# A change to a kernel

A Trainium2 kernel in raw Bass. Each change is traced through the code before it is run; then its result is given, and at the end why.

## The inputs

From the reference program:

~~~python
D_MODEL = 1024
BATCH = 1
SEQ = 512
DEPTH = 2
N_MIXERS = 2
D_FF = 2816
EPS = 1e-6
A_HEADS = 4
A_DK = 128
A_DV = 256
A_QK = A_HEADS * A_DK
A_V = A_HEADS * A_DV
A_CONV = 4
A_CHUNK = 64
A_PROJ = 2 * A_QK + 2 * A_V + 2 * A_HEADS
B_HEADS = 4
B_DH = 128
B_DV = 2 * B_DH
B_QK = B_HEADS * 2 * B_DH
B_V = B_HEADS * B_DV
B_PROJ = 2 * B_QK + B_V
ROPE_THETA = 500000.0
ROPE_DIM = B_DH // 4
Q_BLOCK = 128
N_A = (DEPTH + 1) // 2
N_B = DEPTH // 2
kernel_name = "hybrid_mlstm_diffattn_macaron_adaln"
_drawn_inputs = setup_inputs
def setup_inputs(seed: int = 0) -> dict:
    key = jax.random.key(seed)
    ks = jax.random.split(key, 24)
    f32 = jnp.float32
    def nrm(k, shape, scale):
        return jax.random.normal(k, shape, f32) * scale
    x = nrm(ks[0], (BATCH, SEQ, D_MODEL), 1.0)
    c = nrm(ks[1], (BATCH, D_MODEL), 1.0)
    offs = jax.random.randint(ks[2], (BATCH, 1), 0, 1024, dtype=jnp.int32)
    positions = (offs + jnp.arange(SEQ, dtype=jnp.int32)[None, :]).astype(jnp.int32)
    ada_w = nrm(ks[3], (DEPTH, D_MODEL, 9 * D_MODEL), 0.3 * D_MODEL ** -0.5)
    ada_base = jnp.zeros((DEPTH, 3, 3, D_MODEL), f32).at[:, :, 2, :].set(1.0)
    ada_b = (ada_base + nrm(ks[4], (DEPTH, 3, 3, D_MODEL), 0.02)).reshape(DEPTH, 9 * D_MODEL)
    norm_g = 1.0 + nrm(ks[5], (DEPTH, 3, D_MODEL), 0.02)
    ffn_w13 = nrm(ks[6], (DEPTH, 2, D_MODEL, 2 * D_FF), D_MODEL ** -0.5)
    ffn_w2 = nrm(ks[7], (DEPTH, 2, D_FF, D_MODEL), D_FF ** -0.5)
    a_w_in = nrm(ks[8], (N_A, D_MODEL, A_PROJ), D_MODEL ** -0.5)
    a_conv_w = nrm(ks[9], (N_A, A_CONV, 2 * A_QK), A_CONV ** -0.5)
    a_conv_b = nrm(ks[10], (N_A, 2 * A_QK), 0.02)
    i_bias = nrm(ks[11], (N_A, A_HEADS), 0.1)
    f_bias = jnp.linspace(3.0, 6.0, A_HEADS, dtype=f32)[None, :] + nrm(ks[12], (N_A, A_HEADS), 0.1)
    a_b_if = jnp.concatenate([i_bias, f_bias], axis=-1)
    a_norm_g = 1.0 + nrm(ks[13], (N_A, A_V), 0.02)
    a_w_out = nrm(ks[14], (N_A, A_V, D_MODEL), A_V ** -0.5)
    b_w_in = nrm(ks[15], (N_B, D_MODEL, B_PROJ), D_MODEL ** -0.5)
    b_lam = nrm(ks[16], (N_B, 4, B_DH), 0.1)
    b_norm_g = 1.0 + nrm(ks[17], (N_B, B_DV), 0.02)
    b_w_out = nrm(ks[18], (N_B, B_V, D_MODEL), B_V ** -0.5)
    final_g = 1.0 + nrm(ks[19], (D_MODEL,), 0.02)
    return {"x": x, "c": c, "positions": positions, "ada_w": ada_w, "ada_b": ada_b,
            "norm_g": norm_g, "ffn_w13": ffn_w13, "ffn_w2": ffn_w2,
            "a_w_in": a_w_in, "a_conv_w": a_conv_w, "a_conv_b": a_conv_b, "a_b_if": a_b_if,
            "a_norm_g": a_norm_g, "a_w_out": a_w_out,
            "b_w_in": b_w_in, "b_lam": b_lam, "b_norm_g": b_norm_g, "b_w_out": b_w_out,
            "final_g": final_g}
def setup_inputs(seed=0):
    import zlib
    import numpy as np
    out = dict(_drawn_inputs(seed))
    spreads = {}
    factors = {'a_conv_b': 8.0, 'a_norm_g': 12.773, 'b_norm_g': 23.937, 'final_g': 7.907}
    for name, (base, spread) in spreads.items():
        noise = np.random.default_rng([zlib.crc32(name.encode()), seed]).standard_normal(out[name].shape)
        drawn = base * np.exp(spread * noise) if base else spread * noise
        out[name] = __import__('jax').numpy.asarray(drawn.astype(out[name].dtype))
    for name, factor in factors.items():
        out[name] = (out[name] * factor).astype(out[name].dtype)
    return out
~~~

## The kernel

This version passes the check below. Parts that the changes do not touch are left out, as marked.

~~~python
import math
from contextlib import ExitStack
import numpy as np
import concourse.bass as bass
from concourse import mybir
F32 = mybir.dt.float32
F32R = mybir.dt.float32r
I32 = mybir.dt.int32
ALU = mybir.AluOpType
ACT = mybir.ActivationFunctionType
AX = mybir.AxisListType
P = 128
D = 1024
S = 512
# ... lines 15 to 17 left out
ST = S // P
HEADS = 4
DK = 128
DV = 256
# ... lines 22 to 25 left out
ROPE_DIM = DK // 4
# ... lines 27 to 112 left out
    for _ in range(4):
# ... lines 114 to 118 left out
def build_trunk(nc, x_rows, x_cols, c_row, cols, gate_bias, rope_rows, positions, ada, w13, w2, wa, wb, out):
    ctx = ExitStack()
    with ctx:
        def sem(name):
            return ctx.enter_context(nc.semaphore(name))
        top = [(nc.sbuf_base + 63) // 64 * 64]
        def at(name, shape, dt, offset):
            return nc.alloc_sbuf_tensor_at(name, shape, dt, offset=offset)
# ... lines 127 to 134 left out
        arena_home = top[0]
# ... lines 136 to 143 left out
        sq_home = top[0]
# ... lines 145 to 148 left out
        ada_region = top[0]
        ada_raw = [place(f"ada_raw{i}", [P, 1024])[:, :] for i in range(2)] + raw[RAWS:]
        cond = place("cond", [P, D])
        region = top[0]
        g_hi = place("g_hi", [P, FT, S], F32R)
        g_lo = place("g_lo", [P, FT, S], F32R)
        region_end = top[0]
# ... lines 156 to 187 left out
        zero = at("zero", [P, S], F32R, sq_home)
        assert top[0] <= nc.sbuf_usable_end, (top[0], nc.sbuf_usable_end)
        def carve(parts, start, end):
            made = []
            for name, shape in parts:
                made.append(at(name, shape, F32, start))
                start += int(np.prod(shape[1:])) * 4
            assert start <= end, (parts, start - end)
            return made
        early_ada, x_tok, raw2, raw3 = carve(
            [("early_ada", [P, KT, EARLY, 1024]), ("x_tok", [P, ST, D]), ("raw2", [P, 1024]), ("raw3", [P, 1024])],
            region, region_end)
        early_raw = (raw2, raw3)
        soon, = carve([("soon", [P, 2, 8, 512])], region_end - 32768, region_end)
        fifth_hi, fifth_lo = [at(f"fifth_{n}", [P, 1024], F32R, region + 65536 + 4096 * i)
                              for i, n in enumerate(("hi", "lo"))]
        ada_early = carve([("ada_early0", [P, 1024]), ("ada_early1", [P, 1024])], region_end - 8192, region_end)
        T1, T3, T2, T4 = range(4)
        t_home = ((x_home + 8192, x_home + 12288), (sq_home, sq_home + 4096), (x_home, x_home + 4096),
                  (ada_region, ada_region + 4096))
# ... lines 208 to 213 stand in the diff
            region, region_end)
        a_ws = (a_ws0, a_ws1)
        rows = at("rows", [HEADS, 8, S], F32, region + 3 * 16384)
        row_copy = nc.dram_tensor("row_copy", (2, HEADS, S), F32, kind="Internal").ap()
        WT_OFF = (0, 512, 896, 1152)
        a_wt = carve([("a_wt0", [P, 1280]), ("a_wt1", [P, 1280])], ada_region, region)
# ... lines 220 to 230 stand in the diff
            [(name, [ROPE_DIM, S]) for name in ("b_cos", "b_sin", "trig_a", "trig_b")],
            arena_home + 16384, arena_home + 24576)
        pos_i = at("pos_i", [ROPE_DIM, S], I32, shared_home)
        acc = ctx.enter_context(nc.psum_tensor("acc", [P, 4, S], F32))
        outp = ctx.enter_context(nc.psum_tensor("outp", [P, 2, S], F32))
        stats = ctx.enter_context(nc.psum_tensor("stats", [P, 2, S], F32))
        stat, aux = stats[:, 0, :], stats[:, 1, :]
        cond_bank = outp[:, :, :].rearrange("p a s -> p (a s)")
# ... lines 239 to 241 left out
        unit_done = sem("unit_done")
        half_done = sem("half_done")
        acc_free = [sem(f"acc_free{i}") for i in range(4)]
        out_free = [sem(f"out_free{i}") for i in range(2)]
# ... lines 246 to 304 left out
        a_qk_ready = sem("a_qk_ready")
        f_arg_ready = sem("f_arg_ready")
        f_log_ready = sem("f_log_ready")
        m_rows_ready = sem("m_rows_ready")
        em_row_ready = sem("em_row_ready")
        u_turned = sem("u_turned")
        u_col_ready = sem("u_col_ready")
# ... lines 312 to 317 stand in the diff
        av_done = sem("av_done")
        weights_summed = sem("weights_summed")
        den_done = sem("den_done")
        den_read = sem("den_read")
        a_o_ready = sem("a_o_ready")
        gated_ready = sem("gated_ready")
# ... lines 324 to 328 left out
        a_inv_spread = sem("a_inv_spread")
        a_factor_ready = sem("a_factor_ready")
        trig_arg = sem("trig_arg")
        trig_ready = sem("trig_ready")
        rope_done = sem("rope_done")
        s_done = sem("s_done")
# ... lines 335 to 340 stand in the diff
        v_tile_done = sem("v_tile_done")
        b_sq_ready = sem("b_sq_ready")
        b_pair_ready = sem("b_pair_ready")
        b_ss_done = sem("b_ss_done")
        b_std_ready = sem("b_std_ready")
        b_inv_ready = sem("b_inv_ready")
# ... lines 347 to 352 left out
        def read_out(eng, T, n):
            eng.wait_ge(acc_free[n % 4], T[n % 4] + n // 4 + 1)
# ... lines 355 to 404 left out
        def _(sp):
# ... lines 406 to 432 left out
            def ffn_fast(p):
# ... lines 434 to 475 left out
                sp.wait_ge(unit_done, W)
                sp.dma_start(x[:, :, :], x_copy if p else x_cols).then_inc(x_loaded, 16)
                if p == 2:
                    sp.wait_ge(product_made, FAST_BEFORE[p] + FAST[p])
                    sp.dma_start(pos_i[:, :], positions.broadcast_to([ROPE_DIM, S])).then_inc(pos_loaded, 16)
# ... lines 481 to 524 left out
        def _(pool):
# ... lines 526 to 537 left out
            def first_low(u):
# ... lines 539 to 541 left out
                pool.tensor_tensor(lo[:, :], src[:, :], hi[:, :].bitcast(F32), ALU.subtract).then_inc(lo_ready, 1)
# ... lines 543 to 564 left out
        def _(pe):
            def three(bank, a_hi, a_lo, b_hi, b_lo, start, stop, onto=False):
                pe.matmul(bank, a_hi, b_hi, start=start, stop=False, skip_group_check=onto)
                pe.matmul(bank, a_hi, b_lo, start=False, stop=False, skip_group_check=onto)
                return pe.matmul(bank, a_lo, b_hi, start=False, stop=stop, skip_group_check=onto)
            def block_of(s, n):
                return w_hi[s][:, n * P:(n + 1) * P], w_lo[s][:, n * P:(n + 1) * P]
            def take_acc(T, n):
                if T[n % 4] + n // 4:
                    pe.wait_ge(acc_free[n % 4], T[n % 4] + n // 4)
            def unit(base, more, bank):
# ... lines 576 to 580 left out
                last.then_inc(unit_done, 1)
            def first_group(U, T, n):
                def product(s, k, half):
# ... lines 584 to 586 left out
                    if half == 1 and k == KT - 1:
                        last.then_inc(unit_done, 1)
# ... lines 589 to 610 left out
            def out_product(U, T, q, s, k, early=()):
# ... lines 612 to 617 left out
                if k == KT - 1:
                    last.then_inc(unit_done, 1)
# ... lines 620 to 625 left out
            def v_half(U, T, first):
                for m in range(4):
# ... lines 628 to 630 left out
                    for tt in range(ST):
# ... lines 632 to 635 left out
                        if m == 3 and tt < ST - 1:
                            last.then_inc(v_tile_done, 1)
                    last.then_inc(unit_done, 1)
# ... lines 639 to 660 left out
            def opening_group():
                def product(s, k):
# ... lines 663 to 667 left out
                    if k == KT - 1:
                        last.then_inc(unit_done, 1)
# ... lines 670 to 697 left out
                for s in range(2):
                    pe.matmul(acc[:, s, :], block_of(s, k)[0], h_lo[:, k, :], start=False, stop=True)\
                      .then_inc(unit_done, 1)
                for s in range(2, 4):
                    product(s, k)
            def seven_products(p, j, more=0):
# ... lines 704 to 723 left out
                if j == 1:
                    for k in range(4):
                        pe.wait_ge(acc_free[k], T[k] + PLAIN[p] // 2)
# ... lines 727 to 733 left out
                term(up[:, 1, 0:H2], 0, 1, *factor(T3, 2), True).then_inc(unit_done, 1)
# ... lines 735 to 737 left out
                term(gate[:, 0, 0:H2], 1, 0, *block_of_h(1, 0), False).then_inc(unit_done, 1)
# ... lines 739 to 741 left out
                term(up[:, 0, 0:H2], 2, 0, *factor(T4, 4), False).then_inc(unit_done, 1)
                lows(3)
                pe.wait_ge(tap_done, first + 3)
                term(gate[:, 1, 0:H2], 3, 0, *block_of_h(1, 1), False).then_inc(unit_done, 1)
            def ffn(p):
# ... lines 747 to 751 left out
                for i in range(PLAIN[p] // 2 - 1):
                    for k in range(4):
                        pe.wait_ge(acc_free[k], T[k] + 1 + i)
# ... lines 755 to 760 left out
                def out_tile(j, bank, t, use, more=0, hold=False, between=lambda m: None):
                    pe.wait_ge(out_free[bank], O_FFN[p][bank] + 1 + use + more)
                    for m in range(4):
# ... lines 764 to 770 left out
                        if not hold:
                            last.then_inc(unit_done, 1)
# ... lines 773 to 790 left out
            def out_projection(U, T, O, n, early=()):
                for half in range(2):
                    t = tok(half)
                    for s in range(4, 8):
                        if half and s < 6:
                            pe.wait_ge(out_free[s - 4], O[s - 4] + 1)
# ... lines 797 to 806 left out
                        last.then_inc(unit_done if half else half_done, 1)
            def mixer_a():
                U, T = U_A, T_A
                def gate_unit():
# ... lines 811 to 815 left out
                    last.then_inc(unit_done, 1)
# ... lines 817 to 839 left out
                def mix(h, between=()):
# ... lines 841 to 846 left out
                    pe.wait_ge(out_free[0], O_A[0] + h + 1)
                    pe.wait_ge(out_free[1], O_A[1] + h + 1)
                    for j in range(ST):
# ... lines 850 to 853 left out
                        for d in range(2):
                            c0 = h * DV + d * P
# ... lines 856 to 912 left out
            def mixer_b():
# ... lines 914 to 916 left out
                def chunk(c):
# ... lines 918 to 922 left out
                    for k in range(KT):
# ... lines 924 to 926 left out
                        if c == 15 and k % 2:
                            last.then_inc(unit_done, 1)
                    if c < 15:
                        last.then_inc(v_part_done, 1)
                def scores(n):
                    h, i = divmod(n, ST)
                    if i == 0:
                        pe.wait_ge(rope_done, 4 * h + 4)
                    for c in range(2):
                        take_acc(T, 4 * (2 + n) + 2 + c)
                        pe.matmul(acc[:, 2 + c, 0:(i + 1) * P], b_qk[:, 2 * h + c, i * P:(i + 1) * P],
                                  b_qk[:, 8 + 2 * h + c, 0:(i + 1) * P], start=True, stop=True)\
                          .then_inc(s_done, 1)
                def turn(n):
                    h, i = divmod(n, ST)
                    pe.wait_ge(p_ready, n + 1)
                    pe.wait_ge(out_free[n % 2], O_B[n % 2] + n // 2 + 1)
                    for j in range(i + 1):
                        last = pe.transpose(outp[:, n % 2, j * P:(j + 1) * P],
                                            b_p[n % 2][:, 0, j * P:(j + 1) * P], ident[:, :])
                    last.then_inc(turned, 1)
                def mix(h):
                    for j in range(2):
                        pe.wait_ge(out_free[j], O_B[j] + 1 + 2 * h + 2)
                    if h % 2 == 0:
                        for tt in range(ST):
                            read_out(pe, T, 4 + tt if h == 0 else 4 * (8 + tt // 2) + tt % 2)
                    if 1 <= h <= 2:
                        pe.wait_ge(b_o_ready, h)
                        pe.wait_ge(b_std_ready, h)
# ... lines 957 to 965 stand in the diff
                    if h < 2:
                        pe.matmul(stat[:, :], ones[:, :], b_qk[:, 2 * h, :], start=True, stop=True)\
                          .then_inc(b_ss_done, 1)
                        return
                    for j in range(ST):
                        last = pe.matmul(stat[:, ST * h + j:ST * h + j + 1],
                                         b_qk[:, 2 * h, j * P:(j + 1) * P], ones[:, 0:1], start=True, stop=True)
                    last.then_inc(b_ss_done, 1)
                def spread_inverse(h):
                    pe.wait_ge(b_inv_ready, h - 1)
                    pe.wait_ge(b_factor_ready, h)
                    pe.matmul(aux[:, :], ones[:, :], b_qk[:, 8 + 2 * h, :], start=True, stop=True)\
# ... lines 978 to 1035 left out
        def _(act):
            def high_part(base, more=0, n=1024):
                if 2 <= base < 4:
                    act.wait_ge(early_raw_loaded[base - 2], 16)
                elif base < 2:
                    act.wait_ge(raw_loaded[base], 16)
                else:
                    act.wait_ge(raw_loaded[base % RAWS], 16 * loads(base) + (16 // RAWS) * more)
                    if base > 4:
                        act.wait_ge(unit_done, base + more - SLOTS + 1)
                    else:
                        act.wait_ge(x_turned, KT)
                src = early_raw[base - 2] if 2 <= base < 4 else raw[base % RAWS]
                dst = fifth_hi if base == 4 else w_hi[base % SLOTS]
                act.activation(dst[:, 0:n], src[:, 0:n], ACT.Copy).then_inc(hi_ready, 1)
            def split_high(q, k, t=slice(0, S), bias=None, dst=None):
                act.wait_ge(src_ready, q + 1)
                if bias is None:
                    ins = act.activation(h_hi[:, k, t] if dst is None else dst, buf[k % 2][:, t], ACT.Copy)
                else:
                    ins = act.activation(h_hi[:, k, t], modulated_home(q, k)[:, t], ACT.Identity,
                                         bias=bias[:, k:k + 1])
                ins.then_inc(act_hi_ready, 1)
# ... lines 1059 to 1088 left out
            def gate_of(p, f):
                u, j, F = U_FFN[p] + 2 * f, f % 2, FT * p + f
                act.wait_ge(unit_done, u + 1)
                if F >= 2:
                    act.wait_ge(g_lo_ready, F - 1)
                act.activation(buf[j][:, :], acc[:, 2 * j, :], ACT.Silu).then_inc(acc_free[2 * j], 1)
            def product_high(p, f):
                j = f % 2
                act.wait_ge(acc_free[2 * j + 1], T_FFN[p][2 * j + 1] + f // 2 + 1)
                act.activation(g_hi[:, f, :], buf[j][:, :], ACT.Copy).then_inc(g_hi_ready, 1)
            def fast_pairs(p):
# ... lines 1100 to 1112 left out
                def factor_high(j, n):
# ... lines 1114 to 1117 left out
                    act.wait_ge(unit_done, B + FAST_SLOTS * j + n - SLOTS + 1)
                    act.activation(slot(w_hi[(B + n) % SLOTS], n), two_factors(p, j, n), ACT.Copy).then_inc(hi_ready, 1)
                def tap(j, n):
# ... lines 1121 to 1123 left out
                    act.activation(dst, gate[:, 1, 0:H2], ACT.Copy).then_inc(tap_done, 1)
                def keep_shared(j):
                    act.wait_ge(unit_done, B + FAST_SLOTS * j + 1)
                    if j >= 2:
                        act.wait_ge(product_made, F + j - 1)
                    act.activation(shared[j % 2][:, :], fast_banks(j)[1][:, 1, 0:H2], ACT.Copy).then_inc(shared_kept, 1)
                def fast_gate(j):
                    act.wait_ge(unit_done, B + FAST_SLOTS * (j + 1))
# ... lines 1132 to 1134 left out
                def fast_high(j):
                    act.wait_ge(product_made, F + j + 1)
                    act.activation(g_hi[:, PLAIN[p] + j, :], buf[j % 2][:, :], ACT.Copy).then_inc(g_hi_ready, 1)
# ... lines 1138 to 1205 left out
            def ffn(p):
# ... lines 1207 to 1219 left out
                def out_tile(o, more=0):
                    for m in range(4):
                        high_part(W + 4 * (o + 1) + m, 8 * more, W2_SPLIT[m] * P)
                    act.wait_ge(out_free[o % 2], O_FFN[p][o % 2] + 1 + o // 2 + 1 + more)
# ... lines 1224 to 1226 left out
                def last_tile(half):
                    bank = 1 - half
                    act.wait_ge(out_free[bank], O_FFN[p][bank] + 1 + KT // 2 + half)
# ... lines 1230 to 1236 left out
            def out_projection(U, T, O, r):
# ... lines 1238 to 1241 left out
                def last_tile(o, half):
                    if half and o < 6:
                        act.wait_ge(out_free[o - 4], O[o - 4] + 2)
# ... lines 1245 to 1250 left out
            def mixer_a():
# ... lines 1252 to 1263 left out
                def o_gate(t):
                    act.wait_ge(unit_done, U + 17 + t + 1)
                    act.activation(a_o[:, t, :], stat[:, :], ACT.Tanh, scale=0.5).then_inc(a_o_ready, 1)
                def decays(h):
# ... lines 1268 to 1270 left out
                    for j in range(ST):
                        u = u_col[:, 4 * j + h:4 * j + h + 1]
                        o = WT_OFF[j]
                        ins = act.activation(a_wt[h % 2][:, o:o + P], buf[h % 2][:, j * P:(j + 1) * P],
                                             ACT.Exp, bias=u)
                        if j < ST - 1:
                            ins = act.activation(a_wt[h % 2][:, o + P:o + S - j * P],
                                                 neg_m[:, h, (j + 1) * P:S], ACT.Exp, bias=u)
                    ins.then_inc(decay_ready, 1)
                def head_square(h):
                    for d in range(2):
                        act.wait_ge(out_free[d], O_A[d] + 1 + h + 1)
                    act.activation(a_qk[:, h:h + 5:4, :], a_h[:, 2 * h:2 * h + 2, :], ACT.Square)\
                       .then_inc(a_sq_ready, 1)
                def head_root(h, n, bank):
                    act.wait_ge(a_ss_done, h + n)
                    cs = slice(ST * h, ST * (h + n))
                    act.activation(head_std[:, cs], bank[:, cs], ACT.Sqrt, bias=eps[:, 0:1], scale=1.0 / DV)\
                       .then_inc(a_std_ready, n)
                def keep_factor(h, bank):
                    act.wait_ge(a_inv_spread, h + 1)
                    act.activation(exp_m[:, h, :], bank, ACT.Copy).then_inc(a_factor_ready, 1)
# ... lines 1293 to 1323 left out
                high_part(U + 28)
# ... lines 1325 to 1336 left out
            def v_evac(U, dst, half, before):
                for m in range(3):
                    high_part(U + m + 4)
                for tt in range(2):
                    act.wait_ge(v_tile_done, before + tt + 1)
                    act.activation(dst[:, tt, half * 512:half * 512 + 512], acc[:, tt, :], ACT.Copy)\
                       .then_inc(acc_free[tt], 1)
                high_part(U + 7)
            def mixer_b():
                U, T = U_B, T_B
                def keep_qk(t, bank):
                    act.activation(b_qk[:, QK_TILE[t], :], acc[:, bank, :], ACT.Copy,
                                   scale=DK ** -0.5 if QK_TILE[t] < 8 else 1.0).then_inc(acc_free[bank], 1)
                act.wait_ge(trig_arg, 2)
                act.activation(b_cos[:, :], b_cos[:, :], ACT.Sin).then_inc(trig_ready, 1)
                act.activation(b_sin[:, :], b_sin[:, :], ACT.Sin).then_inc(trig_ready, 1)
                for t in range(4):
# ... lines 1354 to 1360 stand in the diff
                        keep_qk(4 + c, c % 2)
                        high_part(U + 12 + c)
# ... lines 1363 to 1372 stand in the diff
                    if n >= 2:
                        act.wait_ge(turned, n - 1)
                        act.wait_ge(p_ready, n - 1)
                    for c in range(2):
                        act.activation(b_p[n % 2][:, c, 0:(i + 1) * P], acc[:, 2 + c, 0:(i + 1) * P], ACT.Exp,
                                       bias=neg_max[:, n % 2, c:c + 1], accum_out=row_sum[:, n % 2, c:c + 1])\
                           .then_inc(acc_free[2 + c], 1)
                def keep_turned(n):
                    h, i = divmod(n, ST)
# ... lines 1382 to 1390 stand in the diff
                       .then_inc(b_sq_ready, 1)
                def head_root(h):
                    act.wait_ge(b_ss_done, h + 1)
                    if h < 2:
                        act.activation(b_qk[:, 9 + 2 * h, :], stat[:, :], ACT.Sqrt, bias=eps[:, 0:1], scale=1.0 / DV)\
                           .then_inc(b_std_ready, 1)
                        return
                    cs = slice(ST * h, ST * h + ST)
                    act.activation(head_std[:, cs], stat[:, cs], ACT.Sqrt, bias=eps[:, 0:1], scale=1.0 / DV)\
                       .then_inc(b_std_ready, 1)
                def keep_factor(h):
                    act.wait_ge(b_inv_spread, h - 1)
                    act.activation(b_qk[:, 9 + 2 * h, :], aux[:, :], ACT.Copy).then_inc(b_factor_ready, 1)
                for n in range(4 * HEADS):
# ... lines 1405 to 1407 left out
                    if n == 15:
                        split_high(Q_B_OUT + 1, 1)
                        high_part(U + 26)
                    exps(n)
                    if n == 14:
                        high_part(U + 24)
                        high_part(U + 25)
                        act.wait_ge(unit_done, U + 24)
# ... lines 1416 to 1443 left out
            act.activation(cond[:, :], cond_bank, ACT.Copy).then_inc(cond_ready, 1)
# ... lines 1445 to 1451 left out
            def keep_x(k):
                act.wait_ge(x_turned, k + 2)
                act.activation(x[:, k:k + 2, :], acc[:, k % 4:k % 4 + 2, :], ACT.Copy).then_inc(x_kept_act, 1)
# ... lines 1455 to 1512 left out
        def _(dve):
            chain = [0]
            def link(ins):
                chain[0] += 1
                ins.then_inc(dve_step, 1)
# ... lines 1518 to 1520 left out
            def low_part(base, more=0, n=1024):
                dve.wait_ge(hi_ready, base + more + 1)
                s = base % SLOTS
                dve.tensor_tensor(w_lo[s][:, 0:n], raw[base % RAWS][:, 0:n],
                                  w_hi[s][:, 0:n].bitcast(F32), ALU.subtract).then_inc(lo_ready, 1)
            def lows(q, bias, make, t=slice(0, S), last_two=False):
                def low(k):
                    dve.wait_ge(act_hi_ready, q + k + 1)
                    hi = h_hi[:, k, t].bitcast(F32)
                    if bias is None:
                        ins = dve.tensor_tensor(h_lo[:, k, t], buf[k % 2][:, t], hi, ALU.subtract)
                    else:
                        ins = dve.scalar_tensor_tensor(out=h_lo[:, k, t], in0=modulated_home(q, k)[:, t],
                                                       scalar=bias[:, k:k + 1], in1=hi,
                                                       op0=ALU.add, op1=ALU.subtract)
                    ins.then_inc(act_lo_ready, 1)
# ... lines 1537 to 1560 left out
            def norm(n, U, update=None, add=None, mixer=False):
# ... lines 1562 to 1566 left out
                if mixer:
                    dve.tensor_tensor(shift_gap[:, :], ada_v[:, 3 * n, KT // 2:KT], ada_v[:, 3 * n, 0:KT // 2],
                                      ALU.subtract).then_inc(gap_ready, 1)
# ... lines 1570 to 1628 left out
            def take_residual(o, bank, free, t, dyn=None):
                xs = x[:, o, t] if dyn is None else x[:, bass.ds(dyn, 1), :].rearrange("p a s -> p (a s)")
                g = gate_col[:, o:o + 1] if dyn is None else gate_col[:, bass.ds(dyn, 1)]
                dve.scalar_tensor_tensor(out=xs, in0=bank, scalar=g, in1=xs, op0=ALU.mult, op1=ALU.add)\
                   .then_inc(free, 1)
# ... lines 1634 to 1665 left out
            def product(p, f):
                j, F = f % 2, FT * p + f
                dve.wait_ge(unit_done, U_FFN[p] + 2 * f + 2)
                dve.wait_ge(acc_free[2 * j], T_FFN[p][2 * j] + f // 2 + 1)
                dve.tensor_tensor(buf[j][:, :], buf[j][:, :], acc[:, 2 * j + 1, :], ALU.mult)\
                   .then_inc(acc_free[2 * j + 1], 1)
# ... lines 1672 to 1675 left out
            def fast_pairs(p):
# ... lines 1677 to 1688 left out
                def right_sums_soon():
# ... lines 1690 to 1693 left out
                    for k in range(KT // 2):
                        ins = dve.scalar_tensor_tensor(out=mod[:, k, tok(1)], in0=mod[:, KT // 2 + k, tok(1)],
                                                       scalar=shift_gap[:, k:k + 1], in1=mod[:, k, tok(1)],
                                                       op0=ALU.add, op1=ALU.subtract)
                    ins.then_inc(t_summed, 1)
                    dve.wait_ge(t_summed, 4 * p + 2)
                    for k in range(KT // 2):
                        row = KT // 2 + k
                        ins = dve.scalar_tensor_tensor(out=mod[:, row, tok(1)], in0=mod[:, row, tok(1)],
                                                       scalar=shift[:, row:row + 1], in1=mod[:, k, tok(0)],
                                                       op0=ALU.add, op1=ALU.add)
                    ins.then_inc(t_summed, 1)
                def last_right_sum():
                    dve.wait_ge(t_summed, 4 * p + 3)
                    dve.wait_ge(block_whole, KT // 2 * uses_soon(p))
                    dve.tensor_tensor(right_sum(T4), right_sum(T2), right_sum(T4), ALU.subtract).then_inc(t_summed, 1)
                def right_low(i):
# ... lines 1711 to 1713 left out
                    if t == T2:
                        ins = dve.scalar_tensor_tensor(out=t_lo[t][:, :, :], in0=right_sum(t), scalar=-1.0, in1=hi,
                                                       op0=ALU.mult, op1=ALU.subtract)
                    else:
                        ins = dve.tensor_tensor(t_lo[t][:, :, :], right_sum(t), hi, ALU.subtract)
                    ins.then_inc(t_lo_ready, 1)
# ... lines 1720 to 1830 left out
            def ffn(p):
# ... lines 1832 to 1854 left out
                else:
                    dve.wait_ge(cond_ready, 3 if p else 2)
                    for o in range(KT - 2):
# ... lines 1858 to 1861 left out
                        dve.wait_ge(unit_done, W + 4 * o + 4)
# ... lines 1863 to 1874 left out
                dve.wait_ge(unit_done, W + 4 * (KT - 1))
# ... lines 1876 to 1880 left out
                def update():
                    dve.wait_ge(unit_done, W + 4 * KT)
                    take_residual(KT - 1, outp[:, 0, tok(1)], out_free[0], tok(1))
                return update, lambda: add_square(r, KT, tok(1))
            def out_projection(U, r):
                prepare_residual(r, 1.0)
                for o in range(4):
                    dve.wait_ge(unit_done, U + o + 1)
# ... lines 1889 to 1896 left out
                def update(o):
                    dve.wait_ge(unit_done, U + o + 1)
                    bank, free = (outp, out_free) if o < 6 else (acc, acc_free)
                    take_residual(o, bank[:, o % 4, tok(1)], free[o % 4], tok(1))
                return update, lambda o: add_square(r, o + 4, tok(1))
            def v_evac(U, dst, half, before):
                for m in range(3):
                    low_part(U + m + 4)
                for tt in range(2, 4):
                    if tt == 2:
                        dve.wait_ge(v_tile_done, before + 3)
                    else:
                        dve.wait_ge(unit_done, U + 4)
                    dve.tensor_copy(dst[:, tt, half * 512:half * 512 + 512], acc[:, tt, :])\
                       .then_inc(acc_free[tt], 1)
                low_part(U + 7)
            def mixer_a():
                U, T = U_A, T_A
                def gate_low():
# ... lines 1916 to 1918 left out
                    dve.tensor_tensor(both[:, :, 64:64 + 36], src[:, :, 0:36], both[:, :, 0:36].bitcast(F32),
                                      ALU.subtract).then_inc(lo_ready, 1)
                for t in range(8):
                    dve.wait_ge(unit_done, U + t + 1)
# ... lines 1923 to 1927 left out
                    for back in range(1, TAPS):
                        ins = dve.scalar_tensor_tensor(out=y[:, back:S], in0=p[:, 0:S - back],
# ... lines 1930 to 1933 left out
                    ins.then_inc(acc_free[t % 4], 1)
# ... lines 1935 to 1939 left out
                dve.wait_ge(unit_done, U + 9)
# ... lines 1941 to 1977 left out
                def weights(h):
                    dve.wait_ge(decay_ready, h + 1)
                    for j in range(ST):
                        dve.wait_ge(st_done, 4 * h + j + 1)
                        w = a_wt[h % 2][:, WT_OFF[j]:WT_OFF[j] + S - j * P]
                        dve.scalar_tensor_tensor(out=w, in0=acc[:, j, 0:S - j * P], scalar=DK ** -0.5, in1=w,
                                                 op0=ALU.mult, op1=ALU.mult)\
                           .then_inc(acc_free[j], 1)
                    for j in range(1, ST):
# ... lines 1987 to 1991 left out
                        ins = dve.tensor_tensor(a_ws[h % 2][:, n:], w,
# ... lines 1993 to 1995 left out
                    ins.then_inc(weights_summed, 1)
# ... lines 1997 to 2006 left out
                def heads_out(h):
                    dve.wait_ge(av_done, h + 1)
                    for d in range(2):
                        dve.tensor_tensor(a_h[:, 2 * h + d, :], outp[:, d, :], sq[:, :], ALU.mult)\
                           .then_inc(out_free[d], 1)
# ... lines 2012 to 2020 left out
                def inverse(h):
                    cs = slice(ST * h, ST * h + ST)
# ... lines 2023 to 2120 left out
            def mixer_b():
# ... lines 2122 to 2124 left out
                dve.tensor_scalar(neg_lam[:, :], neg_lam[:, :], LAM_INIT, None, ALU.subtract).then_inc(lam_ready, 1)
# ... lines 2126 to 2130 left out
                def rope(t):
# ... lines 2132 to 2134 left out
                    dve.tensor_tensor(b_tmp[:, :], q, b_cos[:, :], ALU.mult).then_inc(dve_step, 1)
                    chain[0] += 1
                    link(dve.tensor_tensor(b_rot[:, :], b_rot[:, :], b_sin[:, :], ALU.mult))
                    dve.tensor_tensor(q, b_tmp[:, :], b_rot[:, :], ALU.add).then_inc(rope_done, 1)
# ... lines 2139 to 2158 left out
                def keep(h):
                    dve.wait_ge(pv_done, h + 1)
                    dve.tensor_copy(b_o[:, 2 * h, :], head_bank(h, 0)).then_inc(dve_step, 1)
                    chain[0] += 1
                    dve.wait_ge(dve_step, chain[0])
                    dve.tensor_copy(b_o[:, 2 * h + 1, :], head_bank(h, 1)).then_inc(b_o_ready, 1)
                def pair(h):
                    dve.wait_ge(b_sq_ready, h + 1)
                    dve.tensor_tensor(b_qk[:, 2 * h, :], b_qk[:, 2 * h, :], b_qk[:, 2 * h + 1, :], ALU.add)\
                       .then_inc(b_pair_ready, 1)
                def inverse(h):
                    cs = slice(ST * h, ST * h + ST)
                    dve.wait_ge(b_std_ready, h + 1)
                    if h < 2:
                        dve.reciprocal(b_qk[:, 9 + 2 * h, :], b_qk[:, 9 + 2 * h, :]).then_inc(b_factor_ready, 1)
                        return
                    link(dve.reciprocal(head_inv[:, cs], head_std[:, cs]))
                    dve.tensor_tensor(b_qk[:, 8 + 2 * h, :].rearrange("p (j k) -> p j k", k=P),
                                      ident[:, :].unsqueeze(1).broadcast_to([P, ST, P]),
                                      head_inv[:, cs].unsqueeze(2).broadcast_to([P, ST, P]), ALU.mult)\
                       .then_inc(b_inv_ready, 1)
                def make(t):
# ... lines 2181 to 2184 left out
                    dve.scalar_tensor_tensor(out=buf[t % 2][:, :], in0=b_o[:, t, :],
                                             scalar=bg_col[:, t % 2:t % 2 + 1], in1=b_qk[:, 9 + 2 * h, :],
                                             op0=ALU.mult, op1=ALU.mult).then_inc(src_ready, 1)
                def low(t):
                    dve.wait_ge(act_hi_ready, Q_B_OUT + t + 1)
                    dve.tensor_tensor(h_lo[:, t, :], buf[t % 2][:, :], h_hi[:, t, :].bitcast(F32), ALU.subtract)\
                       .then_inc(act_lo_ready, 1)
# ... lines 2192 to 2213 stand in the diff
                        rope(4 + n)
                    if n < 11:
                        low_part(U + 12 + n)
                    if n in (7, 11):
                        pair(n // 4 - 1)
                    if n in (6, 10):
                        keep(n // 4 - 1)
# ... lines 2221 to 2227 stand in the diff
                make(3)
                low(2)
                inverse(2)
                low(3)
                keep(3)
                make(4)
# ... lines 2234 to 2251 left out
            for k in range(2):
                dve.wait_ge(x_turned, k + 1)
                dve.tensor_copy(x[:, k, :], acc[:, k, :]).then_inc(x_kept_dve, 1)
# ... lines 2255 to 2313 left out
            for j in range(2):
                dve.memset(outp[:, j, 0:1], 0.0).then_inc(out_free[j], 1)
# ... lines 2316 to 2333 left out
            for j in range(2):
                ins = dve.tensor_scalar(rstd[:, H2 + j * P:H2 + j * P + P], ident[:, :], inv_col[:, j:j + 1], None,
                                        ALU.mult)
            ins.then_inc(rstd_ready, 1)
# ... lines 2338 to 2391 left out
~~~

## The check

Each version is built for the chip and then run in the instruction-level simulator with its race detector on. The run must end, and the outputs must be finite and agree with the reference within bounds. A version can fail by a data race, a semaphore race, a deadlock, NaN or inf, wrong values, a read of memory that it has not written, or a refusal by the build. The simulator fills memory that was never written with NaN and refuses most reads of bytes that still belong to an earlier tile.

## Change 1, to the kernel above

~~~diff
--- before.py
+++ after.py
@@ -208,6 +208,7 @@
         t_hi = [at(f"t_hi{i}", [P, KT // 2, H2], F32R, t_home[i][0]) for i in range(4)]
         t_lo = [at(f"t_lo{i}", [P, KT // 2, H2], F32R, t_home[i][1]) for i in range(4)]
         x_copy = nc.dram_tensor("x_copy", (P, KT, S), F32, kind="Internal").ap()
+        SPLIT = ST - 1
         a_qk, a_v, a_o, a_h, neg_m, exp_m, a_ws0, a_ws1 = carve(
             [("a_qk", [P, 8, S]), ("a_v", [P, ST, 1024]), ("a_o", [P, 8, S]), ("a_h", [P, 8, S]),
              ("neg_m", [P, HEADS, S]), ("exp_m", [P, HEADS, S]), ("a_ws0", [P, S - P]), ("a_ws1", [P, S - P])],
@@ -220,11 +221,17 @@
         y_home = (ada_region, region + 16384)
         y_hi = [at(f"y_hi{i}", [P, S], F32R, y_home[i]) for i in range(2)]
         y_lo = [at(f"y_lo{i}", [P, S], F32R, y_home[i] + 2048) for i in range(2)]
-        b_qk, b_v, b_o, b_at0, b_at1, b_rot, b_tmp = carve(
-            [("b_qk", [P, 16, S]), ("b_v", [P, ST, 1024]), ("b_o", [P, 8, S]),
-             ("b_at0", [P, ST, S]), ("b_at1", [P, ST, S]),
-             ("b_rot", [ROPE_DIM, S]), ("b_tmp", [ROPE_DIM, S])], region, region_end)
-        b_at = (b_at0, b_at1)
+        b_qk, _, b_v3, b_o, _, _, _, b_at30, b_at31 = carve(
+            [("b_qk", [P, 16, S]), ("b_v_home", [P, SPLIT, 1024]), ("b_v3", [P, 1024]), ("b_o", [P, 8, S]),
+             ("b_at_hi0_home", [P, SPLIT, S]), ("b_at_hi1_home", [P, SPLIT, S]), ("b_at_lo1_home", [P, SPLIT, S]),
+             ("b_at30", [P, P]), ("b_at31", [P, P])], region, region_end)
+        b_v_hi = at("b_v_hi", [P, SPLIT, 1024], F32R, region + 32768)
+        b_v_lo = [at(f"b_v_lo{j}", [P, 1024], F32R, arena_home + o) for j, o in enumerate((8192, 12288, 20480))]
+        b_at_hi = [at(f"b_at_hi{i}", [P, SPLIT, S], F32R, region + 65536 + 6144 * i) for i in range(2)]
+        b_at_lo = [at(f"b_at_lo{i}", [P, SPLIT, S], F32R, (sq_home, region + 65536 + 6144 * 2)[i]) for i in range(2)]
+        b_at3 = (b_at30, b_at31)
+        b_rot = at("b_rot", [ROPE_DIM, S], F32, ada_region + 8192)
+        b_tmp = at("b_tmp", [ROPE_DIM, S], F32, ada_region + 10240)
         b_p0, b_p1 = carve([("b_p0", [P, 2, S]), ("b_p1", [P, 2, S])], ada_region, region)
         b_p = (b_p0, b_p1)
         b_cos, b_sin, trig_a, trig_b = carve(
@@ -312,6 +319,7 @@
         row_stored = sem("row_stored")
         neg_m_loaded = sem("neg_m_loaded")
         exp_m_loaded = sem("exp_m_loaded")
+        v_hi_ready = sem("v_hi_ready")
         diag_ready = sem("diag_ready")
         decay_ready = sem("decay_ready")
         st_done = sem("st_done")
@@ -335,6 +343,7 @@
         max_ready = sem("max_ready")
         p_ready = sem("p_ready")
         turned = sem("turned")
+        at_hi_ready = sem("at_hi_ready")
         pv_done = sem("pv_done")
         b_o_ready = sem("b_o_ready")
         v_part_done = sem("v_part_done")
@@ -957,9 +966,11 @@
                     for d in range(2):
                         bank = head_bank(h, d)
                         c0 = h * DV + d * P
-                        for j in range(ST):
-                            last = pe.matmul(bank[:, j * P:S], b_v[:, j, c0:c0 + P],
-                                             b_at[h % 2][:, j, j * P:S], start=j == 0, stop=j == ST - 1)
+                        for j in range(SPLIT):
+                            three(bank[:, j * P:S], b_v_hi[:, j, c0:c0 + P], b_v_lo[j][:, c0:c0 + P],
+                                  b_at_hi[h % 2][:, j, j * P:S], b_at_lo[h % 2][:, j, j * P:S], j == 0, False)
+                        last = pe.matmul(bank[:, SPLIT * P:S], b_v3[:, c0:c0 + P], b_at3[h % 2][:, :],
+                                         start=False, stop=True)
                     last.then_inc(pv_done, 1)
                 def head_sum(h):
                     pe.wait_ge(b_pair_ready, h + 1)
@@ -1354,7 +1365,14 @@
                     act.wait_ge(unit_done, U + t + 1)
                     keep_qk(t, t)
                     high_part(U + t + 4)
-                v_evac(U + 4, b_v, 0, 6)
+                def v_high(tt, half, bank):
+                    act.activation(b_v_hi[:, tt, half * 512:half * 512 + 512], bank, ACT.Copy).then_inc(v_hi_ready, 1)
+                for m in range(3):
+                    high_part(U + m + 8)
+                for tt in range(SPLIT):
+                    act.wait_ge(v_tile_done, 6 + tt + 1)
+                    v_high(tt, 0, acc[:, tt, :])
+                high_part(U + 11)
                 def keep_chunk(c):
                     if c < 12:
                         act.wait_ge(unit_done, U + 8 + c + 1)
@@ -1363,10 +1381,10 @@
                         return
                     if c < 15:
                         act.wait_ge(v_part_done, c - 11)
+                        v_high(c - 12, 1, acc[:, c % 2, :])
                     else:
                         act.wait_ge(unit_done, U + 24)
-                    act.activation(b_v[:, c - 12, 512:1024], acc[:, c % 2, :], ACT.Copy)\
-                       .then_inc(acc_free[c % 2], 1)
+                        act.activation(b_v3[:, 512:1024], acc[:, c % 2, :], ACT.Copy).then_inc(acc_free[c % 2], 1)
                 def exps(n):
                     h, i = divmod(n, ST)
                     act.wait_ge(max_ready, n + 1)
@@ -1382,9 +1400,12 @@
                     act.wait_ge(turned, n + 1)
                     if h >= 2:
                         act.wait_ge(pv_done, h - 1)
-                    act.activation(b_at[h % 2][:, 0:i + 1, i * P:(i + 1) * P],
-                                   outp[:, n % 2, 0:(i + 1) * P].rearrange("p (j k) -> p j k", k=P), ACT.Copy)\
-                       .then_inc(out_free[n % 2], 1)
+                    m = min(i + 1, SPLIT)
+                    ins = act.activation(b_at_hi[h % 2][:, 0:m, i * P:(i + 1) * P],
+                                         outp[:, n % 2, 0:m * P].rearrange("p (j k) -> p j k", k=P), ACT.Copy)
+                    if i == SPLIT:
+                        ins = act.activation(b_at3[h % 2][:, :], outp[:, n % 2, SPLIT * P:S], ACT.Copy)
+                    ins.then_inc(at_hi_ready, 1)
                 def head_square(h):
                     act.wait_ge(b_o_ready, h + 1)
                     act.activation(b_qk[:, 2 * h:2 * h + 2, :], b_o[:, 2 * h:2 * h + 2, :], ACT.Square)\
@@ -2192,22 +2213,47 @@
                 for t in range(4):
                     low_part(U + t + 4)
                     rope(t)
-                v_evac(U + 4, b_v, 0, 6)
+                def v_low(tt, half, bank, free):
+                    cs = slice(half * 512, half * 512 + 512)
+                    dve.wait_ge(v_hi_ready, 0 + SPLIT * half + tt + 1)
+                    dve.tensor_tensor(b_v_lo[tt][:, cs], bank, b_v_hi[:, tt, cs].bitcast(F32), ALU.subtract)\
+                       .then_inc(free, 1)
+                def turned_low(n):
+                    h, i = divmod(n, ST)
+                    m = min(i + 1, SPLIT)
+                    cs = slice(i * P, i * P + P)
+                    dve.wait_ge(at_hi_ready, n + 1)
+                    dve.tensor_tensor(b_at_lo[h % 2][:, 0:m, cs],
+                                      outp[:, n % 2, 0:m * P].rearrange("p (j k) -> p j k", k=P),
+                                      b_at_hi[h % 2][:, 0:m, cs].bitcast(F32), ALU.subtract)\
+                       .then_inc(out_free[n % 2], 1)
+                for m in range(3):
+                    low_part(U + m + 8)
+                for tt in range(SPLIT):
+                    v_low(tt, 0, acc[:, tt, :], acc_free[tt])
+                dve.wait_ge(unit_done, U + 8)
+                dve.tensor_copy(b_v3[:, 0:512], acc[:, SPLIT, :]).then_inc(acc_free[SPLIT], 1)
+                low_part(U + 11)
                 dve.wait_ge(lam_ready, 1)
                 for n in range(4 * HEADS):
                     if n >= 1:
                         combine(n - 1)
+                    if 2 <= n < 15:
+                        turned_low(n - 2)
                     if n == 15:
                         make(0)
                         low_part(U + 24)
                         make(1)
                         low(0)
                         low_part(U + 25)
+                        turned_low(13)
                     if n in (6, 10):
                         rope(4 + n)
                     if n in (13, 14):
                         inverse(n - 13)
                     maxima(n)
+                    if 12 <= n < 12 + SPLIT:
+                        v_low(n - 12, 1, acc[:, n % 2, :], acc_free[n % 2])
                     if n == 11:
                         low_part(U + 12 + n)
                     if n < 12 and n not in (6, 10):
@@ -2221,7 +2267,9 @@
                 low(1)
                 low_part(U + 26)
                 combine(15)
+                turned_low(14)
                 keep(2)
+                turned_low(15)
                 low_part(U + 27)
                 pair(2)
                 make(2)
~~~

### Trace

1. The hunks in order.
- `SPLIT = ST - 1` = 3.
- The B carve: `b_v` becomes `b_v_hi`, `b_v_lo`, `b_v3`. `b_at` becomes `b_at_hi`, `b_at_lo`, `b_at3`. `b_rot` and `b_tmp` move to `ada_region`.
- New semaphores `v_hi_ready` and `at_hi_ready`.
- PE `mix`: three F32R products for j = 0..2, one F32 product for j = 3.
- ACT: `v_evac` becomes `v_high`. `keep_chunk` and `keep_turned` write high parts and no longer free the banks, except in chunk 15.
- DVE: `v_low` and `turned_low` write low parts and increment `acc_free` and `out_free`. The schedule places them before the n loop (the first half of V), in it and in the tail.

2. Bytes. With D_FF = 2816, `g_hi` and `g_lo` take 22 x 2048 = 45056 each, so `region_end` = region + 90112. The carve: `b_qk` ends at 32768, `b_v_home` at 45056, `b_v3` at 49152, `b_o` at 65536, hi0 at 71680, hi1 at 77824, lo1 at 83968, `b_at30` at 84480, `b_at31` at 84992. That is 5120 below the end. The hand offsets region + 32768, 65536, 71680 and 77824 equal the carved homes.

3. Moved scratch. `b_p0` and `b_p1` fill `ada_region` to +8192. `b_rot` is 8192..10240 and `b_tmp` 10240..12288, the size of two ada tiles plus `cond` (12288). They lie on `cond`, whose second half starts at 10240. Does anything still read `cond` in mixer B? `a_wt1` already covers 5120..10240 in mixer A. The printed lines show `cond` filled at the opening; its other uses are left out, so a late read of 10240..12288 is not excluded by a printed line.

4. Arena. `b_v_lo` takes 8192..12288, 12288..16384 and 20480..24576. `b_cos` and `b_sin` are 16384..20480, which is skipped. The third overlaps `trig_a` and `trig_b`. Could their last read come after `v_low(2, 0)`? `trig_arg` reaches 2 before ACT runs the two Sin instructions on `b_cos` and `b_sin`, and ACT later raises `v_hi_ready`, on which the DVE write waits. The code that fills the trig scratch is left out, but its results are complete at that point. What else lives in 8192..16384 of the arena is left out.

5. `b_at_lo[0]` is 6144 bytes at `sq_home`. `t_home` places two 4096-byte tiles there (4 x 256 x 4), so 8192 bytes are available. Would a square for the next norm overwrite it? Its last reader is `mix(2)`, and `add_square` follows the output projection, which needs all heads. The squares of the norm before mixer B feed `h_hi`, and so the units that precede turn 0. It closes by dataflow.

6. V, first half. ACT waits `v_tile_done` 7, 8, 9 and writes `b_v_hi`, giving `v_hi_ready` 1, 2, 3. DVE waits 0+0+tt+1 = 1, 2, 3, reads the same bank and increments `acc_free[tt]`. The fourth tile waits `unit_done` U+8, the old U+4+4, and frees bank 3. Each bank gets one increment, as before. ACT has finished with a bank before DVE reads it, so no bank × quadrant is shared by two engines. `high_part` U+8..U+10 then U+11 and the matching `low_part` calls are those of the removed `v_evac`.

7. V, second half. Chunks 12, 13, 14 give `v_hi_ready` 4, 5, 6, and DVE at n = 12, 13, 14 waits 3+tt+1 = 4, 5, 6. Chunk 15 goes to `b_v3` and ACT frees bank 1. `acc_free[0]` counts 1 for qk, 1 for V and 8 for the even chunks = 10. PE in `mix(2)` asks n = 32, 33, 36, 37, that is T+9, T+9, T+10, T+10 on banks 0, 1, 0, 1. These match. Two engines increment `acc_free[1]`. Chunk 15's increment follows its matmuls, which must take the bank after chunk 13 is released, so the increments are ordered. Heads 0 and 1 read only columns 0..511 and are covered by the n = 4..7 waits (T+2).

8. Could `v_low` at n deadlock because ACT has not reached `keep_chunk(n)`? The old DVE code calls `low_part(U + 12 + n)` after `maxima(n)`, and it waits for the `high_part(U + 12 + c)` that sits inside `keep_chunk(c)` with c = n. The new wait stands in that same place. PE needs chunk 12's release only for chunk 14, and chunk 13's for chunk 15. No cycle follows from the printed lines.

9. Turned tiles. `turned_low` runs 0..12 at n = 2..14, 13 at n = 15, then 14 and 15 in the tail: all sixteen once and in order. ACT raises `at_hi_ready` once per n; for i = 3 the increment is on the second activation, and ScalarE is strict FIFO with completion increments. Bank n%2 is freed once. `turn(n+2)` wants O + n//2 + 2, which `turned_low(n)` supplies. `mix(h)` wants O + 2h + 3: the opening one plus 2(h+1). These agree.

10. Does n-2 fit ACT's order? `exps(n)` waits `turned` n-1, thus `turn(n-2)`, which needs only `combine(n-2)`. DVE at n waits for `keep_turned(n-2)` before `maxima(n)`, so ACT must call it before `exps(n)`. Those calls are in lines 1416 to 1443, left out. With the call one or two tiles behind, either order has its inputs: `combine(n-1)` is already issued. At n = 15 `turned_low(13)` follows `low(0)`, which needs the first high split, fed by `make(0)` just before. In the tail, `turned_low(14)` precedes `keep(2)`, and `mix(2)` needs only turns through 11. `turned_low(15)` follows `keep(2)`, which needs `pv_done` 3, and `mix(3)` is the only PE mix waiting on it. No printed cycle.

11. Reuse. High parts of head 2 wait `pv_done` ≥ 1, head 3 ≥ 2. The low parts follow `at_hi_ready`, so they inherit that wait. PE reads after `out_free`, incremented by DVE after both low and high are written, `b_at3` included.

12. Coverage in `mix`. Row block j is read at columns j*128..511, and turn i writes rows 0..min(i,2) at column block i, so every i ≥ j is written. Block 3 needs only column block 3, which is `b_at3`. The first product at j = 0 has start and covers all 512 columns; the rest have start False and the last has stop. The first_mm clearing happens once per bank, as the Trainium skill's PSUM page requires.

13. Legality and values. Shapes match: `outp[:, n % 2, 0:m * P]` seen as [P, m, 128] against [P, m, 128]. DVE takes one PSUM input and one SBUF input. F32R operands are written through F32R tiles, then read as F32 by bitcast. Stationary and moving have the same type in each matmul. High plus low products drop only lo × lo, as the dense units do.

14. Weighing. Counts, coverage, bank hand-over and reuse all close on printed lines. The riskiest new accesses are the low parts on borrowed homes, `b_v_lo` in the arena and `b_tmp` on `cond`, whose other users are partly left out. For the values themselves, `read_out` and `out_free` now count the DVE increments that follow the last write. The forecast is a pass, with the residual risk in those hidden homes and in ACT's hidden call order.

Verdict before the run: it passes the check (chance of passing: 80 in 100).

### Result

The version passed the check. It also gave the right result on a Trainium2 chip.

## Why change 1 passed

A near version deadlocked:

~~~text
DeadlockException: Deadlock detected!
simulate(): machine quiescent with 17 timeline(s) still parked — deadlock:
  core 0 I-10960: parked on SemWait { wait: SyncWait { sync_type: semaphore, id: 123, ant_name: Some("src_ready"), wait_mode: sem_ge_imm, wait_value: Some(81), wait_reg: None }, receive_overhead_ns: 8 }
  core 0 I-15321: parked on SemWait { wait: SyncWait { sync_type: semaphore, id: 222, ant_name: Some("at_hi_ready"), wait_mode: sem_ge_imm, wait_value: Some(14), wait_reg: None }, receive_overhead_ns: 7 }
[cut]
~~~

From that version to this one:

~~~diff
--- before.py
+++ after.py
@@ -2239,5 +2239,5 @@
                     if n >= 1:
                         combine(n - 1)
-                    if n >= 2:
+                    if 2 <= n < 15:
                         turned_low(n - 2)
                     if n == 15:
@@ -2247,4 +2247,5 @@
                         low(0)
                         low_part(U + 25)
+                        turned_low(13)
                     if n in (6, 10):
                         rope(4 + n)
~~~

The rule comes from the code: both queues run in order, so DVE must raise `src_ready` before it blocks on anything ACT issues after `split_high`.

The fragile place is n = 15. ACT's `split_high` waits `src_ready`, which DVE raises in `make`. DVE's `turned_low(13)` waits `at_hi_ready` for 13 + 1 = 14, which ACT raises in `keep_turned(13)`.

The near version used `if n >= 2:`, so DVE met `turned_low(13)` ahead of `make(0)` and `make(1)`. The message shows I-15321 parked on `at_hi_ready` 14 and I-10960 parked on `src_ready` 81. The first is `turned_low(13)`. The second is likely ACT's `split_high` for the output projection. Each needs what the other queue has behind its stop. The value of `Q_B_OUT` and ACT's call of `keep_turned` are left out, so which make gives 81 is not shown.

This version has `if 2 <= n < 15:` and puts `turned_low(13)` after `low_part(U + 25)`. `make(0)` and `make(1)` now come first, ACT leaves its split and reaches `keep_turned(13)`. Both versions place `turned_low(13)` before `maxima(15)`, so bank 1 is still freed once, in order.

The trace in hindsight. The forecast was right. Step 10 came closest to the deciding point: it saw that `turned_low(13)` follows `low(0)` and `make(0)`. It did not ask what ACT needs before `keep_turned(13)`. Its phrase "either order has its inputs" spoke only of `combine(n-1)`, and the near run shows the `make` calls are needed too.

Step 1 is false: "no longer free the banks, except in chunk 15". For c < 12 `keep_chunk` still calls `keep_qk`, which increments `acc_free[bank]`. Step 7 counts these correctly.

Three smaller statements are too narrow. Step 8 says that PE needs the releases of chunks 12 and 13 only for chunks 14 and 15, but `read_out` in `mix(2)` also waits for them (T+9 on banks 0 and 1), as step 7 counts. Step 10 says that `turn(n-2)` needs only `combine(n-2)`, but `turn` also waits `out_free`, which for n ≥ 4 needs `turned_low(n-4)`. Step 14 says that `read_out` now counts DVE increments, but the tenth on bank 1 is ACT's, from chunk 15.

Steps 3, 4 and 10 rested on left-out lines. The pass settles, for this run, the doubts about `cond`, the arena and ACT's hidden call order.

To carry over. When a bank's release moves from one engine to another that also feeds the first, check at each special iteration that the new wait stands after every increment the first engine needs before it can reach the awaited instruction.
